# A change to a kernel

A Trainium2 kernel in raw Bass. Each change is traced through the code before it is run; then its result is given, and at the end why.

## The inputs

From the reference program:

~~~python
D_MODEL = 1024
BATCH = 1
SEQ = 512
DEPTH = 2
N_MIXERS = 2
N_MLA = (DEPTH + 1) // 2
N_HGRN = DEPTH // 2
MLA_HEADS = 8
MLA_Q_LORA = 512
MLA_KV_LORA = 256
MLA_NOPE = 128
MLA_ROPE = 64
MLA_V = 128
ROPE_BASE = 10000.0
ATTN_BLOCK = 128
HGRN_HEADS = 8
HGRN_DK = D_MODEL // HGRN_HEADS
HGRN_DV = D_MODEL // HGRN_HEADS
HGRN_CHUNK = 32
D_FF = 4 * D_MODEL
EPS = 1e-6
DEPTH_2 = 1
HEAD_DIM = 64
DSA_HEADS = 16
DSA_KV_DIM = 64
IDX_HEADS = 8
IDX_DIM = 32
DSA_TOPK = 256
NSA_HEADS = 16
NSA_KV_HEADS = 2
NSA_GROUP = NSA_HEADS // NSA_KV_HEADS
CMP_BLOCK = 32
CMP_STRIDE = 16
SEL_BLOCK = 64
SEL_TOPN = 4
WINDOW = 512
SSD_INNER = 2 * D_MODEL
SSD_HEAD_DIM = 64
SSD_HEADS = SSD_INNER // SSD_HEAD_DIM
SSD_GROUPS = 4
SSD_HPG = SSD_HEADS // SSD_GROUPS
SSD_STATE = 128
SSD_CONV_DIM = SSD_INNER + 2 * SSD_GROUPS * SSD_STATE
CONV_WIDTH = 4
SSD_CHUNK = 128
D_FF_2 = 4 * D_MODEL
Q_BLOCK = 128
NEG = -1e30
D_IN = sum(IN_SPLITS)
_drawn_inputs = setup_inputs
def setup_inputs(seed=0):
    out = dict(first_inputs(seed))
    for name, value in second_inputs(seed + 1).items():
        if name != "x":
            out[name + "_2"] = value
    return out
def setup_inputs(seed=0):
    import zlib
    import numpy as np
    out = dict(_drawn_inputs(seed))
    spreads = {}
    factors = {'hgrn_lb_logits': 8.0,
     'norm1_g_2': 6.174,
     'dsa_q_norm_2': 8.0,
     'dsa_k_norm_2': 8.0,
     'nsa_q_norm_2': 8.0,
     'nsa_k_norm_2': 8.0,
     'nsa_cmp_pos_2': 8.0,
     'ssd_conv_b_2': 8.0,
     'ssd_d_2': 8.0,
     'ssd_norm_g_2': 8.0,
     'norm2_g_2': 4.874}
    for name, (base, spread) in spreads.items():
        noise = np.random.default_rng([zlib.crc32(name.encode()), seed]).standard_normal(out[name].shape)
        drawn = base * np.exp(spread * noise) if base else spread * noise
        out[name] = jnp.asarray(drawn.astype(out[name].dtype))
    for name, factor in factors.items():
        out[name] = (out[name] * factor).astype(out[name].dtype)
    return out
~~~

## The kernel

This version passes the check below. Parts that the changes do not touch are left out, as marked.

~~~python
from contextlib import ExitStack
import numpy as np
import concourse.bass as bass
from concourse import mybir
P = 128
F32 = mybir.dt.float32
F32R = mybir.dt.float32r
I32 = mybir.dt.int32
ALU = mybir.AluOpType
ACT = mybir.ActivationFunctionType
AX_X = mybir.AxisListType.X
T = 512
D = 1024
NT = D // P
QT = T // P
RING = 4
BLK = 8
# ... lines 18 to 20 left out
TOPK = 128
# ... lines 22 to 29 left out
GRPS, HPG = 4, 8
# ... lines 31 to 45 left out
FIRST = {}
N_BLOCKS = 0
for _name, _n in COUNTS:
    FIRST[_name] = N_BLOCKS
    N_BLOCKS += _n
SPLITS = [(FIRST["mlp0_up0"], FIRST["nsa_cmp"]), (FIRST["nsa_out"], N_BLOCKS)]
def is_split(b):
    return any(lo <= b < hi for lo, hi in SPLITS)
# ... lines 54 to 114 left out
class Memory:
    def __init__(self, nc, ctx):
# ... lines 117 to 120 left out
        self.ring = sb("ring", RING, BLK * P)
# ... lines 122 to 124 left out
        self.sq = sb("sq", 2, T)
        self.ssum = sb("ssum", T)
        self.root = sb("root", 96)
        self.inv = sb("inv", 96)
        def at(name, place, *free, dt=F32):
            return nc.alloc_sbuf_tensor_at(name, [P, *free], dt, offset=START + 4 * place)
# ... lines 131 to 141 left out
        self.a_lo = at("a_lo", 28672, NT, T, dt=F32R)
# ... lines 143 to 145 left out
        tiles = lambda x: x.rearrange("p s (b t) -> p (s b) t", t=T)
        self.in_hi, self.in_lo = tiles(self.ring_hi), tiles(self.ring_lo)
        self.ps = ctx.enter_context(nc.psum_tensor("ps", [P, 8 * T], F32))
    def sem(self, name):
        if name not in self.sem_of:
            self.sem_of[name] = self.new_sem(name)
        return self.sem_of[name]
    def past(self, name, kind):
        names = list(NORMS)
        return sum(NORMS[n][KINDS.index(kind)] for n in names[:names.index(name)])
    def norm_bank(self, name):
        return self.bank(6 if name.startswith("norm_") else 7)
    def bank(self, b, rows=slice(0, P)):
        return self.ps[rows, b * T:(b + 1) * T]
    def t(self, name, n, rows=slice(0, P), at=0):
        return self.tab[rows, TABS[name] + at:TABS[name] + at + n]
    def c(self, name, k=0, rows=slice(0, P)):
        return self.col[rows, COLS[name] + k:COLS[name] + k + 1]
# ... lines 164 to 172 left out
def stream_weights(sp, M, wall, blocks):
    for u in range(RING):
        sp.dma_start(M.ring[:, u, :], wall[u]).then_inc(M.sem(f"weights_in{u}"), 16)
    def load(b, i=None):
        step = 0 if i is None else i * RING
        if is_split(b - RING):
            sp.wait_ge(M.sem("blocks_split"), step + (splits_before(b - RING) + 1))
        else:
            sp.wait_ge(M.sem("blocks_used"), step + (b - RING + 1))
        src = wall[b] if i is None else wall[bass.ds(step + b, 1), :, :].rearrange("a p n -> (a p) n")
        sp.dma_start(M.ring[:, b % RING, :], src).then_inc(M.sem(f"weights_in{b % RING}"), 16)
    edges = sorted({RING, blocks} | {e + RING for pair in SPLITS for e in pair if e + RING < blocks})
    for start, end in zip(edges, edges[1:]):
# ... lines 186 to 190 left out
        for b in range(start + turns * RING, end):
            load(b)
# ... lines 193 to 222 stand in the diff
def block_tile(M, b, j):
    return M.ring[:, b % RING, j * P:(j + 1) * P]
def wait_block(pe, M, b, i=None, step=0):
    need = 16 * (b // RING + 1)
    pe.wait_ge(M.sem(f"weights_in{b % RING}"), need if i is None else i * (16 * step // RING) + need)
def gemm_pe(pe, M, name, tiles, per_tile, rhs, unroll, banks=4, looped=True, first_wait=None):
    used, free = M.sem("blocks_used"), M.sem(f"{name}_free")
    def tile(i, u):
        pe.wait_ge(free, u + 1 if i is None else i * unroll + (u + 1))
        for blk in range(per_tile):
            b = FIRST[name] + u * per_tile + blk
            wait_block(pe, M, b, i, unroll * per_tile)
# ... lines 235 to 250 left out
    pe.matmul(out, w_hi, hi, start=start, stop=False)
    pe.matmul(out, w_hi, lo, start=False, stop=False)
    return pe.matmul(out, w_lo, hi, start=False, stop=stop)
def gemm_split_pe(pe, M, name, tiles, per_tile, hi, lo, unroll, banks=4, first_wait=None, looped=True):
    used, free = M.sem("blocks_used"), M.sem(f"{name}_free")
    def tile(i, u, wait=None):
        pe.wait_ge(free, u + 1 if i is None else i * unroll + (u + 1))
        for blk in range(per_tile):
            b = FIRST[name] + u * per_tile + blk
            wait_split(pe, M, b, i, unroll * per_tile)
# ... lines 261 to 266 left out
    for u in range(unroll if looped else tiles):
        tile(None, u, first_wait if u == 0 else None)
    if looped:
# ... lines 270 to 283 stand in the diff
                tile(i, u)
    else:
        for u in range(tiles):
            tile(None, u)
def gemm_ready(eng, M, name, tiles, banks):
    eng.wait_ge(M.sem(f"{name}_free"), banks + tiles)
def norm_act(act, M, name, src, n, dim):
    for k in range(n):
        if k >= 2:
            act.wait_ge(M.sem("norm_summed"), k - 1 + M.past(name, "summed"))
        act.activation(M.sq[:, k % 2, :], src(k), ACT.Square).then_inc(M.sem("norm_squared"), 1)
    norm_act_root(act, M, name, dim)
def norm_act_root(act, M, name, dim):
    act.wait_ge(M.sem("norm_total"), 1 + M.past(name, "total"))
    act.activation(M.root[:, 0:QT], M.norm_bank(name)[:, 0:QT], ACT.Sqrt, bias=M.eps, scale=1.0 / dim)\
       .then_inc(M.sem("norm_root"), 1)
def norm_total_pe(pe, M, bank, src, first=True, last=True):
# ... lines 301 to 309 left out
    pe.wait_ge(M.sem("norm_summed"), n + M.past(name, "summed"))
# ... lines 311 to 318 left out
        dve.wait_ge(M.sem("norm_squared"), k + 1 + M.past(name, "squared"))
        if k == 0:
            dve.tensor_copy(M.ssum[:, :], M.sq[:, 0, :]).then_inc(M.sem("norm_summed"), 1)
# ... lines 322 to 324 left out
               .then_inc(M.sem("norm_summed"), 1)
# ... lines 326 to 364 left out
def att_divide_dve(dve, M, A, V, n, base, gate=None):
# ... lines 366 to 385 left out
    for at, n_col in ((0, 512), (512, 384), (1024, 384)):
        c = act.activation(V.pt[:, at:at + n_col], M.ps[:, 3 * T + at:3 * T + at + n_col], ACT.Copy)
    c.then_inc(M.sem(f"{A}_kept"), 1)
def att_out_pe(pe, M, A, V, n, base, values, bank, rows=slice(0, P)):
# ... lines 390 to 396 left out
        p0, at = M.carve(at, 1280)
        p1, at = M.carve(at, 1280)
        self.p = [p0, p1]
        self.pt, at = M.carve(at, 1408)
        self.top, at = M.carve(at, 2, QT)
        self.ntop, at = M.carve(at, 2, QT)
        self.sum, at = M.carve(at, 2, QT)
        self.inv, at = M.carve(at, 2, QT)
        self.end = at
def tile_at(buf, t):
# ... lines 407 to 429 stand in the diff
        b = M.big
# ... lines 431 to 445 left out
def rope_angles_dve(dve, M, R):
# ... lines 447 to 451 left out
    for out, quarter in ((R.ra, 0.0), (R.rb, 0.25)):
# ... lines 453 to 462 left out
        dve.tensor_scalar(R.rest, R.rest, quarter * TURN, PI, ALU.add, ALU.min)
# ... lines 464 to 477 stand in the diff
def rope_swap_act(act, R, src):
    act.activation(R.ra, src, ACT.Copy)
# ... lines 480 to 496 left out
        b, at = FIRST["mla_rope"] + pair // 2, 4 * (pair % 2)
# ... lines 498 to 502 left out
            mm.then_inc(M.sem("blocks_used"), 1)
# ... lines 504 to 516 left out
        mm.then_inc(M.sem("blocks_used"), 1)
# ... lines 518 to 547 left out
        act.wait_ge(M.sem("blocks_used"), FIRST["mla_rope"] + pair // 2 + 1)
# ... lines 549 to 551 left out
        act.wait_ge(M.sem("blocks_used"), FIRST["mla_heads"] + h + 1)
# ... lines 553 to 567 left out
def mla_dve(dve, M, R):
# ... lines 569 to 584 left out
    for h in range(MLA_H):
# ... lines 586 to 592 stand in the diff
def split_before(name):
    names = list(SPLIT_NORMS)
    return sum(SPLIT_NORMS[n] for n in names[:names.index(name)])
def split_norm_dve(dve, M, name, src, gain, hi, lo, before=None):
    def scale(k):
# ... lines 598 to 615 left out
def split_input_dve(dve, M, name, gain, lo, before=None):
    split_norm_dve(dve, M, name, lambda k: M.h[:, k, :], gain, lambda k: M.a_hi[:, k, :], lambda k: lo[:, k, :], before)
# ... lines 618 to 624 left out
def mlp_pe(pe, M, name, norm, a_lo):
    for part in range(2):
        if part:
            gemm_ready(pe, M, f"{name}_down0", NT, 2)
        gemm_split_pe(pe, M, f"{name}_up{part}", HALF, 1, lambda k: M.a_hi[:, k, :], lambda k: a_lo[:, k, :], 4,
                      first_wait=None if part else wait_scaled(pe, M, norm))
        pe.wait_ge(M.sem(f"{name}_hidden"), HALF * (part + 1) + 2)
        gemm_split_pe(pe, M, f"{name}_down{part}", NT, 2, lambda k: M.hid_hi[:, k, :], lambda k: M.hid_lo[:, k, :],
                      2, banks=2)
# ... lines 634 to 639 stand in the diff
        return act.activation(M.sq[:, u % 2, :], M.bank(u % 4), ACT.Relu)
    gemm_out(act, M, f"{name}_up{part}", HALF, 1, 4, 4, move, given=(part == 0))
def hidden_dve(dve, M, name, part):
    if part == 0:
        dve.drain().then_inc(M.sem(f"{name}_hidden"), 2)
    else:
        dve.wait_ge(M.sem("blocks_used"), FIRST[f"{name}_up1"])
    with dve.Fori(0, HALF // 4) as i:
        for u in range(4):
            dve.wait_ge(M.sem(f"{name}_up{part}_free"), i * 4 + (u + 5))
            dve.tensor_tensor(M.ssum[:, :], M.sq[:, u % 2, :], M.sq[:, u % 2, :], ALU.mult)
# ... lines 651 to 656 stand in the diff
def mlp_act(act, M, name, norm):
    mlp_input_act(act, M, name, norm)
    down = f"{name}_down1"
    hidden_act(act, M, name, 0)
# ... lines 661 to 685 stand in the diff
    def __init__(self, M):
        b = M.big
        (self.sq, self.f, self.sg, self.v, self.k, self.logf, self.b, self.d_ref, self.d_last,
# ... lines 689 to 696 left out
        small = lambda n, k=1: M.extra[:, 3, 8 * n:8 * (n + k)]
# ... lines 698 to 705 stand in the diff
    t = [R.tmp[:, n, :] for n in range(5)]
    dve.tensor_tensor(t[0], l0, l1, ALU.max)
# ... lines 708 to 715 stand in the diff
    dve.drain()
# ... lines 717 to 727 left out
def hgrn_pe(pe, M, R):
    used = M.sem("blocks_used")
    readers = ["hg_banks_free", "hg_banks_free", "hg_v", "hg_gate_free"]
    def project(j, i, ahead, between=None):
        b = FIRST["hgrn_heads"] + 4 * ahead + j
        pe.wait_ge(M.sem("blocks_split"), i * 4 + (splits_before(b) + 1))
# ... lines 734 to 822 left out
        act.wait_ge(M.sem("blocks_used"), i * 4 + (FIRST["hgrn_heads"] + 4 * ahead + 3))
# ... lines 824 to 828 left out
        act.wait_ge(M.sem("blocks_used"), i * 4 + (FIRST["hgrn_heads"] + 4 * (ahead + 1)))
# ... lines 830 to 838 left out
        act.activation(R.e_neg, R.d_ref, ACT.Exp, scale=-1.0).then_inc(M.sem("hg_exp"), 1)
# ... lines 840 to 863 left out
def hgrn_dve(dve, M, R):
# ... lines 865 to 869 left out
    def front(i, ahead):
# ... lines 871 to 877 left out
        dve.wait_ge(M.sem("hg_logf"), i + (ahead + 1))
# ... lines 879 to 884 left out
        dve.wait_ge(M.sem("hg_exp"), i * 4 + (4 * ahead + 2))
        dve.tensor_tensor(R.q_rel, R.sq, R.e_ref, ALU.mult)
        dve.tensor_tensor(R.k_rel, R.k, R.e_neg, ALU.mult)
        dve.drain().then_inc(M.sem("hg_rel"), 1)
# ... lines 889 to 894 stand in the diff
        dve.drain().then_inc(M.sem("hg_gate_free"), 1)
    def body(i, nxt):
# ... lines 897 to 922 left out
        split_dve(dve, R.norm, tile_at(R.y_hi, i), tile_at(R.y_lo, i)).then_inc(M.sem("hg_y_split"), 1)
# ... lines 924 to 927 left out
# ... lines 928 to 934 stand in the diff
SCALE_64 = 0.125
def head_norms_pe(pe, M, name, n):
    for k in range(n):
        pe.wait_ge(M.sem("norm_squared"), k + 1 + M.past(name, "squared"))
# ... lines 939 to 941 left out
        mm.then_inc(M.sem("norm_summed"), 1)
    pe.wait_ge(M.sem("norm_inverse"), 1 + M.past(name, "inverse"))
    for k in range(n):
        if k >= 2:
            pe.wait_ge(M.sem("norm_scaled"), k - 1 + M.past(name, "scaled"))
# ... lines 947 to 951 left out
    for k, src in enumerate(srcs):
        if k >= 2:
            act.wait_ge(M.sem("norm_summed"), k - 1 + M.past(name, "summed"))
        act.activation(M.sq[:, k % 2, :], src, ACT.Square).then_inc(M.sem("norm_squared"), 1)
    n = len(srcs)
    act.wait_ge(M.sem("norm_summed"), n + M.past(name, "summed"))
# ... lines 958 to 963 left out
    for k, (src, gain) in enumerate(zip(srcs, gains)):
# ... lines 965 to 968 left out
class Pairs:
    def __init__(self, M, name, unroll, q, att, staged, kinds, y, more=None):
        self.more = more
        self.name, self.unroll, self.q, self.att, self.staged, self.kinds, self.y = \
# ... lines 973 to 981 left out
    def stage_pool(self, pool, M):
        A, per, each = self.name, len(self.units), len(self.units) // self.unroll
# ... lines 984 to 997 left out
    def pe(self, pe, M, extra=None):
        A, V, per = self.name, self.att, len(self.units)
# ... lines 1000 to 1007 left out
        def turn(i, nxt):
            for n, (u, half, kind) in enumerate(self.units):
# ... lines 1010 to 1015 left out
                first = kind == 0
                if extra and kind == 0:
                    extra(i, u, half, bank)
                    first = False
# ... lines 1020 to 1030 left out
    def act(self, act, M):
        A, V, per = self.name, self.att, len(self.units)
# ... lines 1033 to 1044 left out
    def dve(self, dve, M, gate=None):
        A, V, per = self.name, self.att, len(self.units)
# ... lines 1047 to 1066 left out
    used, blocks = M.sem("blocks_used"), 1 + per_tile
# ... lines 1068 to 1083 left out
def branch_out_act(act, M, name, per_tile, unroll):
    with act.Fori(0, NT // unroll) as i:
        for u in range(unroll):
            act.wait_ge(M.sem(f"{name}_free"), i * unroll + (u + 1))
            act.wait_ge(M.sem("blocks_used"), i * (unroll * (1 + per_tile)) + FIRST[name] + u * (1 + per_tile) + 1)
            act.activation(M.sq[:, u % 2, :], M.bank(2 * (u % 2)), ACT.Sigmoid).then_inc(M.sem("gates_ready"), 1)
def branch_out_dve(dve, M, name, per_tile, unroll, before, first=False, last=False):
    dve.drain().then_inc(M.sem(f"{name}_free"), 2)
# ... lines 1092 to 1097 stand in the diff
            m = tile_at(M.m, t)
            if first:
                dve.tensor_tensor(m, M.bank(2 * (u % 2) + 1), M.sq[:, u % 2, :], ALU.mult)
            else:
                dve.tensor_tensor(M.ssum[:, :], M.bank(2 * (u % 2) + 1), M.sq[:, u % 2, :], ALU.mult)
# ... lines 1103 to 1108 stand in the diff
    dve.wait_ge(M.sem(f"{name}_y"), PAIRS)
    for k in range(NT):
        split_dve(dve, y[:, k, :], M.hid_hi[:, k, :], M.hid_hi[:, NT + k, :]).then_inc(M.sem("y_split"), 1)
def branch_of_pairs_pe(pe, M, name, before):
    branch_out_pe(pe, M, f"{name}_out", M.hid_hi[:, 0:NT, :], M.hid_hi[:, NT:2 * NT, :], 1, 2,
                  lambda blk: pe.wait_ge(M.sem("y_split"), before + NT))
# ... lines 1115 to 1126 left out
        self.mask, at = M.carve(self.att.end, 1280)
        self.staged, at = M.carve(at, 4, T)
        self.iw, at = M.carve(at, QT, 8)
        self.best, at = M.carve(at, 8)
# ... lines 1131 to 1133 left out
    used, free = M.sem("blocks_used"), M.sem("dsa_in_free")
# ... lines 1135 to 1146 left out
    for n, src in enumerate((R.value_t, R.proj[:, 5, :])):
# ... lines 1148 to 1166 left out
        act.wait_ge(M.sem("blocks_used"), FIRST["dsa_in"] + t + 1)
# ... lines 1168 to 1199 left out
def dsa_ready_dve(dve, M, R):
    dve.memset(R.ikz, 0.0)
# ... lines 1202 to 1207 stand in the diff
        s = R.mask[:, CAUSAL_AT[i]:CAUSAL_AT[i] + S_LEN[i]]
# ... lines 1209 to 1214 left out
            n += 1
# ... lines 1216 to 1221 stand in the diff
# ... lines 1222 to 1225 left out
                   [M.c("dsa_k")] + [M.c("dsa_q")] * 8)
# ... lines 1227 to 1245 stand in the diff
assert T <= 512, "the window of 512 tokens holds all keys up to the query"
class Nsa:
# ... lines 1248 to 1262 left out
        self.masks, at = M.carve(self.att.end, 2, 1280)
        self.staged, at = M.carve(at, 2, T)
        self.pt_staged, at = M.carve(at, 2, 2 * P)
        self.vcmp, at = M.carve(at, 4, 32)
        self.vz, at = M.carve(at, QT, P)
        self.gates, at = M.carve(at, 48, QT)
        self.imp, at = M.carve(at, 8, SEL_N)
        self.z, at = M.carve(at, 8, 36)
        self.rank, at = M.carve(at, 64)
        self.gt, at = M.carve(at, 8, 64)
        self.eq, at = M.carve(at, 8, 64)
        self.scores, at = M.carve(at, 8, SEL_N)
        self.top, at = M.carve(at, 16)
        self.sum, at = M.carve(at, 16)
        self.part, at = M.carve(at, P)
# ... lines 1278 to 1280 left out
    def stage_pt(self, pool, i, u):
        for half in range(2):
            at = i * (2 * P) + (8 * P * half + u * P)
            src = self.pt_flat[:, at:at + P] if isinstance(i, int) else self.pt_flat[:, bass.ds(at, P)]
            pool.tensor_copy(self.pt_staged[:, half, u * P:(u + 1) * P], src)
def nsa_pe(pe, M, R):
    used = M.sem("blocks_used")
# ... lines 1288 to 1295 left out
                mm = pe.matmul(M.bank(4 + n)[:, 0:NCMP], block_tile(M, FIRST["nsa_cmp"] + b, 2 * j + n),
                               src[:, l, :], start=(l == 0), stop=(l == 31))
        mm.then_inc(used, 1)
    gemm_ready(pe, M, "nsa_in", 15, 4)
    for n, src in enumerate((R.vs, R.vw, R.ng)):
# ... lines 1301 to 1332 left out
def nsa_act(act, M, R):
# ... lines 1334 to 1338 left out
    act.wait_ge(M.sem("blocks_used"), FIRST["nsa_cmp"] + 8)
# ... lines 1340 to 1355 left out
    for n in range(4):
        act.wait_ge(M.sem("nsa_cmp_less_top"), n + 1)
        act.activation(R.p[:, n, :], R.p[:, n, :], ACT.Exp).then_inc(M.sem("nsa_cmp_exp"), 1)
# ... lines 1359 to 1363 left out
def nsa_dve(dve, M, R):
    dve.memset(R.kcmp, 0.0)
    dve.memset(R.vcmp, 0.0)
# ... lines 1367 to 1372 stand in the diff
        for part in range(2):
            at = COLS["cmp_pos"] + 32 * n + 16 * part
            pos = M.col[:, at:at + 16].unsqueeze(2).broadcast_to([P, 16, NCMP])
# ... lines 1376 to 1381 stand in the diff
    wide = lambda x: x.unsqueeze(2).broadcast_to([P, 16, 32])
    four = lambda x: x.unsqueeze(1).broadcast_to([P, 4, P])
# ... lines 1384 to 1394 left out
    for n in range(4):
# ... lines 1396 to 1409 left out
        part = R.part.rearrange("p (i n) -> p i n", n=32)
# ... lines 1411 to 1422 left out
    for r in range(8):
        own = R.imp[:, r, :].unsqueeze(2).broadcast_to([P, 8, 8])
        other = R.imp[:, r, :].unsqueeze(1).broadcast_to([P, 8, 8])
        square = lambda x: x.rearrange("p (a b) -> p a b", b=8)
# ... lines 1427 to 1429 left out
    dve.tensor_tensor(R.eq, R.eq, M.t("before", 64).unsqueeze(1).broadcast_to([P, 8, 64]), ALU.mult)
# ... lines 1431 to 1446 left out
        at = i * 2 + (16 * (kind + 1) + 8 * half + u)
# ... lines 1448 to 1450 left out
def input_norm_pe(pe, M, name):
    for k in range(NT):
        pe.wait_ge(M.sem("norm_squared"), k + 1 + M.past(name, "squared"))
        mm = norm_total_pe(pe, M, M.norm_bank(name), M.sq[:, k % 2, :], first=(k == 0), last=(k == NT - 1))
        mm.then_inc(M.sem("norm_summed"), 1)
# ... lines 1456 to 1468 stand in the diff
def input_norm_dve(dve, M, name, gain):
    norm_dve_root(dve, M, name)
    scale_dve(dve, M, name, lambda k: M.h[:, k, :], lambda k: M.a[:, k, :], gain, NT)
STEPS = 10
N_STATE = QT - 1
class Ssd:
    def __init__(self, M):
        tiles = [M.big[:, n, :] for n in range(16)]
        at = 0
        for _ in range(21):
# ... lines 1479 to 1481 left out
        self.conv = [take(6), take(6)]
# ... lines 1483 to 1503 left out
    used = M.sem("blocks_used")
# ... lines 1505 to 1553 left out
        bank = 6 if pair % 2 == 0 else 3
# ... lines 1555 to 1568 left out
    for n, src in enumerate((R.acum, R.dt)):
# ... lines 1570 to 1596 left out
def ssd_act(act, M, R):
    def project(g, s):
        n = STEPS * g + s + 1
        if s < 6:
            act.wait_ge(M.sem("ssd_conv"), 6 * g + s + 1)
            src = R.conv[g % 2][s]
        else:
            act.wait_ge(M.sem("blocks_used"), FIRST["ssd_in"] + n + 1)
            src = M.bank(n % 2)
# ... lines 1606 to 1610 left out
    def mix(g, s):
# ... lines 1612 to 1614 left out
        if 1 <= s <= 8:
# ... lines 1616 to 1618 left out
            act.activation(R.c_dec[e % 2], M.bank(4 + e % 2), ACT.Exp).then_inc(M.sem("ssd_exp_c"), 1)
            act.activation(R.decay[e % 2], R.decay[e % 2], ACT.Exp).then_inc(M.sem("ssd_decay"), 1)
    def squares(s):
        for k in ssd_squares(s):
            act.wait_ge(M.sem("ssd_y"), k + 1)
            if k >= 2:
# ... lines 1625 to 1632 stand in the diff
    for n, dst in enumerate((R.acol, R.dtc)):
        act.activation(dst, M.bank(2 + n).rearrange("p (c x) -> p c x", c=QT)[:, :, 0:32], ACT.Copy)
    act.drain().then_inc(M.sem("ssd_dt_kept"), 1)
    project(0, 2)
# ... lines 1637 to 1643 stand in the diff
    for g in range(GRPS):
        for s in range(STEPS):
# ... lines 1646 to 1662 left out
def ssd_dve(dve, M, R):
    dve.drain().then_inc(M.sem("ssd_free"), 2)
    r32 = slice(0, 32)
    def project(g, s):
        n = STEPS * g + s + 1
        if s < 6:
            dve.wait_ge(M.sem("blocks_used"), FIRST["ssd_in"] + n + 1)
            tile = 4 * g + s if s < 4 else (16 + g if s == 4 else 20 + g)
            w = [M.c("conv_w", 24 * k + tile) for k in range(4)]
            out, src = R.conv[g % 2][s], M.bank(n % 2)
            dve.tensor_scalar(out, src, w[3], M.c("conv_b", tile), ALU.mult, ALU.add)
            dve.drain()
            for back in (1, 2, 3):
                dve.scalar_tensor_tensor(out=out[:, back:T], in0=src[:, 0:T - back], scalar=w[3 - back],
                                         in1=out[:, back:T], op0=ALU.mult, op1=ALU.add)
# ... lines 1678 to 1688 stand in the diff
    def states(g):
# ... lines 1690 to 1727 left out
    def sums(s):
        for k in ssd_squares(s):
            dve.wait_ge(M.sem("norm_squared"), k + 1 + M.past("ssd_norm", "squared"))
# ... lines 1731 to 1734 left out
            dve.drain().then_inc(M.sem("norm_summed"), 1)
# ... lines 1736 to 1746 left out
    dve.memset(R.dt, 0.0)
# ... lines 1748 to 1756 stand in the diff
    dve.drain()
# ... lines 1758 to 1779 left out
    dve.wait_ge(M.sem("ssd_last"), 1)
# ... lines 1781 to 1787 stand in the diff
        for s in range(STEPS):
# ... lines 1789 to 1801 left out
    def scale():
        split_norm_dve(dve, M, "ssd_norm", lambda k: R.y[:, k, :], lambda k: M.c("ssd_norm", k),
                       lambda k: M.hid_lo[:, k, :], lambda k: M.hid_hi[:, k, :])
# ... lines 1805 to 1816 stand in the diff
            x = R.conv[g % 2][s]
            pool.tensor_tensor(x, x, R.sig[n % 2], ALU.mult).then_inc(M.sem("ssd_x"), 1)
    def mix(g, s):
# ... lines 1820 to 1828 left out
        if 1 <= s <= 8:
            e = s - 1
            pool.wait_ge(M.sem("ssd_exp_c"), 8 * g + e + 1)
# ... lines 1832 to 1838 stand in the diff
        for s in range(STEPS):
            if s != 1:
                mix(g, s)
            if g + 1 < GRPS:
# ... lines 1843 to 1859 stand in the diff
    mlp_input_act(act, M, "ff", "norm_5")
    for part in range(2):
# ... lines 1862 to 1877 stand in the diff
        dsa = Dsa(M)
# ... lines 1879 to 1882 left out
        def _(sp):
# ... lines 1884 to 1890 left out
        def _(pool):
# ... lines 1892 to 1909 stand in the diff
        @block.tensor
        def _(pe):
# ... lines 1912 to 1926 left out
        def _(act):
# ... lines 1928 to 1943 left out
        def _(dve):
            dve.wait_ge(M.sem("inputs_in"), 64)
# ... lines 1946 to 1951 stand in the diff
            norm_dve_root(dve, M, "norm_2")
            split_input_dve(dve, M, "norm_2", lambda k: M.c("gains", 32 + k), M.a_lo)
# ... lines 1954 to 1969 left out
def lay_weights(v):
    wall = np.zeros((N_BLOCKS, P, BLK * P), np.float32)
    def put(name, tiles):
        n = dict(COUNTS)[name]
        tiles = np.asarray(tiles)
# ... lines 1975 to 1977 left out
    def put_mlp(name, up, down):
        up, down = pack(up).reshape(2, -1, P, P), pack(down).reshape(NT, 2, -1, P, P)
        for part in range(2):
# ... lines 1981 to 2078 left out
~~~

## The check

Each version is built for the chip and then run in the instruction-level simulator with its race detector on. The run must end, and the outputs must be finite and agree with the reference within bounds. A version can fail by a data race, a semaphore race, a deadlock, NaN or inf, wrong values, a read of memory that it has not written, or a refusal by the build. The simulator fills memory that was never written with NaN and refuses most reads of bytes that still belong to an earlier tile.

## Change 1, to the kernel above

~~~diff
--- before.py
+++ after.py
@@ -193,30 +193,38 @@
     for u in range(RING):
         sp.wait_ge(M.sem(f"weights_in{u}"), 16 * len(range(u, blocks, RING)))
 def split_slot(M, b):
-    if b < FIRST["dsa_in"]:
+    if b < FIRST["dsa_in"] or b >= FIRST["ff_up0"]:
         return M.ring_hi[:, b % RING, :], M.ring_lo[:, b % RING, :], RING
     return M.ring2_hi[:, b % 2, :], M.ring2_lo[:, b % 2, :], 2
-def split_block(pool, M, b, i=None, step=0, fresh=False):
-    ones = M.t("ones", P).unsqueeze(1).broadcast_to([P, BLK, P])
-    tiles = lambda x: x.rearrange("p (k c) -> p k c", c=P)
-    hi, lo, slots = split_slot(M, b)
-    wait_block(pool, M, b, i, step)
+def load_high(pool, M, b, i=None, step=0, fresh=False):
+    hi, _, slots = split_slot(M, b)
+    at = 0 if i is None else i * step
     if not fresh:
-        pool.wait_ge(M.sem("blocks_used"), (0 if i is None else i * step) + (b - slots + 1))
-    pool.tensor_tensor(tiles(hi), tiles(M.ring[:, b % RING, :]), ones, ALU.mult)
-    pool.drain()
-    pool.tensor_tensor(lo, M.ring[:, b % RING, :], hi.bitcast(F32), ALU.subtract)
-    pool.drain().then_inc(M.sem("blocks_split"), 1)
-def split_weights(pool, M, lo, hi):
+        pool.wait_ge(M.sem("blocks_used"), at + (b - slots + 1))
+    src = wall_block(M, b, i, step)
+    pool.dma_start(hi, src).then_inc(M.sem(f"high_in{b % RING}"), 16)
+def wall_block(M, b, i, step):
+    if i is None:
+        return M.wall[b]
+    return M.wall[bass.ds(i * step + b, 1), :, :].rearrange("a p n -> (a p) n")
+def high_count(b):
+    return sum(is_split(n) for n in range(b % RING, b + 1, RING))
+def high_weights(pool, M, lo, hi):
     turns = (hi - lo) // RING
     if turns > 1:
         with pool.Fori(0, turns) as i:
             for u in range(RING):
-                split_block(pool, M, lo + u, i, RING)
+                load_high(pool, M, lo + u, i, RING)
     else:
         turns = 0
     for b in range(lo + turns * RING, hi):
-        split_block(pool, M, b)
+        load_high(pool, M, b)
+def rest_block(dve, M, b, i=None, step=0):
+    hi, lo, _ = split_slot(M, b)
+    wait_block(dve, M, b, i, step)
+    need = 16 * high_count(b)
+    dve.wait_ge(M.sem(f"high_in{b % RING}"), need if i is None else i * (16 * step // RING) + need)
+    dve.tensor_tensor(lo, M.ring[:, b % RING, :], hi.bitcast(F32), ALU.subtract).then_inc(M.sem("blocks_split"), 1)
 def wait_split(pe, M, b, i=None, step=0):
     count = splits_before(b) + 1
     pe.wait_ge(M.sem("blocks_split"), count if i is None else i * step + count)
@@ -270,14 +278,20 @@
         with pe.Fori(1, tiles // unroll) as i:
             for u in range(unroll):
                 tile(i, u)
-def gemm_out(eng, M, name, tiles, per_tile, unroll, banks, move, looped=True, given=False):
+def gemm_out(eng, M, name, tiles, per_tile, unroll, banks, move, looped=True, given=False, ahead=None):
     used, free = M.sem("blocks_used"), M.sem(f"{name}_free")
     if not given:
         eng.drain().then_inc(free, banks)
     def tile(i, u):
-        done = FIRST[name] + (u + 1) * per_tile
+        first = FIRST[name] + u * per_tile
+        done = first + per_tile
+        for blk in range(per_tile - 1):
+            if ahead:
+                ahead(first + blk, i, unroll * per_tile)
         eng.wait_ge(used, done if i is None else i * (unroll * per_tile) + done)
         move(u if i is None else i * unroll + u, u).then_inc(free, 1)
+        if ahead:
+            ahead(done - 1, i, unroll * per_tile)
     if looped:
         with eng.Fori(0, tiles // unroll) as i:
             for u in range(unroll):
@@ -407,23 +421,24 @@
     if isinstance(t, int):
         return buf[:, t, :]
     return buf[:, bass.ds(t, 1), :].rearrange("p a b -> p (a b)")
-def to_m_act(act, M, name, per_tile, unroll, banks):
+def to_m_act(act, M, name, per_tile, unroll, banks, ahead=None):
     squared, summed = M.sem("norm_squared"), M.sem("norm_summed")
     def move(t, u):
         act.wait_ge(summed, t + (1 + M.past(name, "summed")))
         act.activation(M.sq[:, u % 2, :], M.bank(u % banks), ACT.Square).then_inc(squared, 1)
         return act.activation(tile_at(M.m, t), M.bank(u % banks), ACT.Copy)
-    gemm_out(act, M, name, NT, per_tile, unroll, banks, move)
+    gemm_out(act, M, name, NT, per_tile, unroll, banks, move, looped=False, ahead=ahead)
     norm_act_root(act, M, name, D)
-def to_m_dve(dve, M, name):
+def to_m_dve(dve, M, name, ahead=None):
     squared, summed = M.sem("norm_squared"), M.sem("norm_summed")
     dve.memset(M.ssum[:, :], 0.0)
     dve.drain().then_inc(summed, 2)
-    with dve.Fori(0, NT // 2) as i:
-        for u in range(2):
-            dve.wait_ge(squared, i * 2 + (u + 1) + M.past(name, "squared"))
-            dve.tensor_tensor(M.ssum[:, :], M.ssum[:, :], M.sq[:, u, :], ALU.add)
-            dve.drain().then_inc(summed, 1)
+    for t in range(NT):
+        dve.wait_ge(squared, t + 1 + M.past(name, "squared"))
+        dve.tensor_tensor(M.ssum[:, :], M.ssum[:, :], M.sq[:, t % 2, :], ALU.add)
+        dve.drain().then_inc(summed, 1)
+        if ahead:
+            ahead(FIRST[name] + t, None, 0)
     norm_dve_root(dve, M, name)
 class Mla:
     def __init__(self, M):
@@ -464,14 +479,19 @@
         dve.drain()
         dve.tensor_scalar(out, R.rest, -PI, None, ALU.max)
         dve.drain()
-    dve.nop().then_inc(M.sem("rope_angles"), 1)
+    dve.nop().then_inc(M.sem("small_ready"), 1)
 def rope_tables_act(act, M, R):
-    act.wait_ge(M.sem("rope_angles"), 1)
+    act.wait_ge(M.sem("small_ready"), 1)
     act.activation(R.sin, R.ra, ACT.Sin)
     act.activation(R.cos, R.rb, ACT.Sin)
-    act.drain().then_inc(M.sem("rope_waves"), 1)
+    act.drain().then_inc(M.sem("small_done"), 1)
+def mla_ahead(eng, M, split):
+    def ahead(b, i, step):
+        if b >= FIRST["mla_o"] + 5:
+            split(eng, M, b + 3)
+    return ahead
 def rope_sign_dve(dve, M, R):
-    dve.wait_ge(M.sem("rope_waves"), 1)
+    dve.wait_ge(M.sem("small_done"), 1)
     dve.tensor_scalar(R.sin, R.sin, M.c("sign"), None, ALU.mult)
     dve.memset(R.krz, 0.0)
     dve.drain()
@@ -586,7 +606,7 @@
         att_divide_dve(dve, M, "mla", R.att, h, 0)
         if h + 1 < MLA_H:
             att_mask_dve(dve, M, "mla", R.att, h + 1, 0, mask, MLA_SCALE)
-    to_m_dve(dve, M, "mla_o")
+    to_m_dve(dve, M, "mla_o", mla_ahead(dve, M, rest_block))
     add_norm_dve(dve, M, "mla_o", lambda k: M.c("gains", 8 + k))
 HALF = 16
 SPLIT_NORMS = {"norm_1": 8, "norm_2": 8, "norm_3": 8, "norm_4": 8, "ssd_norm": 16, "norm_5": 8}
@@ -634,6 +654,8 @@
 def mlp_norm_pe(pe, M, name, norm, a_lo):
     input_norm_pe(pe, M, norm)
     mlp_pe(pe, M, name, norm, a_lo)
+def rest_ahead(dve, M):
+    return lambda b, i, step: rest_block(dve, M, b + split_slot(M, b)[2], i, step)
 def hidden_act(act, M, name, part):
     def move(t, u):
         act.wait_ge(M.sem(f"{name}_hidden"), t + (HALF * part + 1))
@@ -651,6 +673,7 @@
             dve.drain()
             split_dve(dve, M.ssum[:, :], tile_at(M.hid_hi, i * 4 + u), tile_at(M.hid_lo, i * 4 + u))\
                 .then_inc(M.sem(f"{name}_hidden"), 1)
+            rest_block(dve, M, FIRST[f"{name}_up{part}"] + u + RING, i, 4)
 def mlp_input_act(act, M, name, norm):
     act.drain().then_inc(M.sem(f"{name}_up0_free"), 4)
     split_input_act(act, M, norm)
@@ -661,25 +684,45 @@
     gemm_out(act, M, f"{name}_down0", NT, 2, 2, 2,
              lambda t, u: act.activation(tile_at(M.m, t), M.bank(u % 2), ACT.Copy))
     hidden_act(act, M, name, 1)
-    with act.Fori(0, NT // 2) as i:
+    def square(i, u):
+        act.wait_ge(M.sem(f"{down}_free"), u + 3 if i is None else i * 2 + (u + 3))
+        act.activation(M.sq[:, u % 2, :], tile_at(M.m, u if i is None else i * 2 + u), ACT.Square)\
+           .then_inc(M.sem("norm_squared"), 1)
+    with act.Fori(0, NT // 2 - 1) as i:
         for u in range(2):
-            act.wait_ge(M.sem(f"{down}_free"), i * 2 + (u + 3))
-            act.activation(M.sq[:, u, :], tile_at(M.m, i * 2 + u), ACT.Square).then_inc(M.sem("norm_squared"), 1)
+            square(i, u)
+    for u in (NT - 2, NT - 1):
+        square(None, u)
     norm_act_root(act, M, f"{name}_down", D)
 def mlp_dve(dve, M, name, gain):
     down = f"{name}_down1"
     hidden_dve(dve, M, name, 0)
+    with dve.Fori(0, HALF // 4) as i:
+        for u in range(4):
+            rest_block(dve, M, FIRST[f"{name}_down0"] + u + RING, i, 4)
     hidden_dve(dve, M, name, 1)
     dve.memset(M.ssum[:, :], 0.0)
     dve.drain().then_inc(M.sem(f"{down}_free"), 2)
-    with dve.Fori(0, NT // 2) as i:
+    def add(i, u):
+        at = lambda n, per: n if i is None else i * per + n
+        dve.wait_ge(M.sem("blocks_used"), at(FIRST[down] + 2 * (u + 1), 4))
+        m = tile_at(M.m, at(u, 2))
+        dve.tensor_tensor(m, m, M.bank(u % 2), ALU.add).then_inc(M.sem(f"{down}_free"), 1)
+        dve.wait_ge(M.sem("norm_squared"), at(u + 1 + M.past(f"{name}_down", "squared"), 2))
+        dve.tensor_tensor(M.ssum[:, :], M.ssum[:, :], M.sq[:, u % 2, :], ALU.add)
+        dve.drain().then_inc(M.sem("norm_summed"), 1)
+    with dve.Fori(0, NT // 2 - 1) as i:
         for u in range(2):
-            dve.wait_ge(M.sem("blocks_used"), i * 4 + (FIRST[down] + 2 * (u + 1)))
-            m = tile_at(M.m, i * 2 + u)
-            dve.tensor_tensor(m, m, M.bank(u), ALU.add).then_inc(M.sem(f"{down}_free"), 1)
-            dve.wait_ge(M.sem("norm_squared"), i * 2 + (u + 1) + M.past(f"{name}_down", "squared"))
-            dve.tensor_tensor(M.ssum[:, :], M.ssum[:, :], M.sq[:, u, :], ALU.add)
-            dve.drain().then_inc(M.sem("norm_summed"), 1)
+            for blk in range(2):
+                rest_block(dve, M, FIRST[down] + 2 * u + blk + RING, i, 4)
+            add(i, u)
+    for u in (NT - 2, NT - 1):
+        if name == "mlp0":
+            for blk in range(2):
+                rest_block(dve, M, FIRST[down] + 2 * u + blk + RING)
+        else:
+            rest_block(dve, M, FIRST["dsa_in"] + u - (NT - 2))
+        add(None, u)
     norm_dve_root(dve, M, f"{name}_down")
     add_norm_dve(dve, M, f"{name}_down", gain)
 class Hgrn:
@@ -698,8 +741,8 @@
         self.lb, self.one_lb = small(0), small(1)
         self.tmp = small(2, 5).rearrange("p (n c) -> p n c", c=8)
 def hgrn_bounds_act(act, M, R):
-    act.wait_ge(M.sem("hg_logits"), 1)
-    act.activation(R.tmp[:, 1:3, :], R.tmp[:, 1:3, :], ACT.Exp).then_inc(M.sem("hg_logits_exp"), 1)
+    act.wait_ge(M.sem("small_ready"), 2)
+    act.activation(R.tmp[:, 1:3, :], R.tmp[:, 1:3, :], ACT.Exp).then_inc(M.sem("small_done"), 1)
 def hgrn_bounds_dve(dve, M, R):
     l0 = M.col[:, COLS["lb"]:COLS["lb"] + 8]
     l1 = M.col[:, COLS["lb"] + 8:COLS["lb"] + 16]
@@ -708,8 +751,8 @@
     dve.drain()
     dve.tensor_tensor(t[1], l0, t[0], ALU.subtract)
     dve.tensor_tensor(t[2], l1, t[0], ALU.subtract)
-    dve.drain().then_inc(M.sem("hg_logits"), 1)
-    dve.wait_ge(M.sem("hg_logits_exp"), 1)
+    dve.drain().then_inc(M.sem("small_ready"), 1)
+    dve.wait_ge(M.sem("small_done"), 2)
     dve.tensor_tensor(t[3], t[1], t[2], ALU.add)
     dve.drain()
     dve.reciprocal(t[4], t[3])
@@ -889,6 +932,8 @@
         dve.wait_ge(M.sem("hg_exp"), i * 4 + (4 * ahead + 4))
         dve.tensor_tensor(R.k_dec, R.k, R.e_last, ALU.mult)
         dve.drain().then_inc(M.sem("hg_dec"), 1)
+        for j in range(4):
+            rest_block(dve, M, FIRST["hgrn_heads"] + 4 * (ahead + 1) + j, None if isinstance(i, int) else i, 4)
     def front_rest():
         dve.tensor_tensor(R.q_dec, R.sq, R.e_b, ALU.mult)
         dve.tensor_tensor(R.gate, R.sg, M.bank(3), ALU.mult)
@@ -928,7 +973,7 @@
     with dve.Fori(0, 7) as i:
         body(i, True)
     body(7, False)
-    to_m_dve(dve, M, "hgrn_o")
+    to_m_dve(dve, M, "hgrn_o", rest_ahead(dve, M))
     add_norm_dve(dve, M, "hgrn_o", lambda k: M.c("gains", 40 + k))
 LOWER, UPPER = slice(0, 64), slice(64, P)
 HALVES = (LOWER, UPPER)
@@ -1092,6 +1137,8 @@
     before()
     with dve.Fori(0, NT // unroll) as i:
         for u in range(unroll):
+            for blk in range(per_tile):
+                rest_block(dve, M, FIRST[name] + u * (1 + per_tile) + blk + 2, i, unroll * (1 + per_tile))
             dve.wait_ge(M.sem("gates_ready"), i * unroll + (u + 1 + NT * BRANCHES.index(name)))
             dve.wait_ge(M.sem("blocks_used"), i * (unroll * (1 + per_tile)) + FIRST[name] + (u + 1) * (1 + per_tile))
             t = i * unroll + u
@@ -1103,6 +1150,7 @@
                 dve.drain()
                 dve.tensor_tensor(m, m, M.ssum[:, :], ALU.add)
             dve.drain().then_inc(M.sem(f"{name}_free"), 1)
+            rest_block(dve, M, FIRST[name] + u * (1 + per_tile) + per_tile + 2, i, unroll * (1 + per_tile))
             if last:
                 split_dve(dve, m, tile_at(M.in_hi, t), tile_at(M.in_lo, t)).then_inc(M.sem("mix_split"), 1)
 def split_y_dve(dve, M, name, y):
@@ -1202,6 +1250,8 @@
     dve.tensor_copy(R.mask[:, 0:P], M.t("causal", P))
     dve.drain().then_inc(M.sem("zeroed"), 1)
 def dsa_dve(dve, M, R):
+    for t in range(6):
+        rest_block(dve, M, FIRST["dsa_in"] + t + 2)
     dve.wait_ge(M.sem("dsa_iw"), 1)
     n = 0
     for i in range(1, QT):
@@ -1216,6 +1266,9 @@
     for i in range(1, QT):
         s = R.mask[:, CAUSAL_AT[i]:CAUSAL_AT[i] + S_LEN[i]]
         for r in range(TOPK // 8):
+            n = TOPK // 8 * (i - 1) + r
+            if n % 4 == 0 and n // 4 < 8:
+                rest_block(dve, M, FIRST["dsa_in"] + 8 + n // 4)
             dve.max(R.best, s)
             dve.drain()
             dve.match_replace(s, R.best, s, TAKEN)
@@ -1227,19 +1280,17 @@
     R.pairs.dve(dve, M)
     branch_out_dve(dve, M, "dsa_out", 1, 2, lambda: split_y_dve(dve, M, "dsa", R.y), first=True)
 def dsa_pool(pool, M, R):
-    first = FIRST["dsa_in"]
-    pool.wait_ge(M.sem("mlp1_hidden"), 2 * HALF + 2)
-    pool.wait_ge(M.sem("blocks_used"), FIRST["mlp1_down1"])
-    for b in range(2):
-        split_block(pool, M, first + b, fresh=True)
+    for k in range(2):
+        pool.wait_ge(M.sem("blocks_used"), FIRST["dsa_in"] + k - RING + 1)
+        load_high(pool, M, FIRST["dsa_in"] + k, fresh=True)
     rows = M.residual.rearrange("(k p) t -> p k t", p=P)
     for n in range(2):
         tiles = slice(4 * n, 4 * n + 4)
         pool.wait_ge(M.sem("norm_added"), 4 * n + 4 + M.past("mlp1_down", "added"))
         pool.dma_start(rows[:, tiles, :], M.h[:, tiles, :]).then_inc(M.sem(f"residual_out{n}"), 16)
-    split_weights(pool, M, first + 2, FIRST["dsa_out"])
+    high_weights(pool, M, FIRST["dsa_in"] + 2, FIRST["dsa_out"] + 2)
     pairs_pool(pool, M, R.pairs, "dsa_norm", 9)
-    split_weights(pool, M, FIRST["dsa_out"], FIRST["nsa_in"])
+    high_weights(pool, M, FIRST["dsa_out"] + 2, FIRST["nsa_in"])
 def pairs_pool(pool, M, pairs, normed, n):
     pool.wait_ge(M.sem("norm_scaled"), n + M.past(normed, "scaled"))
     pairs.stage_pool(pool, M)
@@ -1367,6 +1418,8 @@
     dve.memset(R.vz, 0.0)
     dve.memset(R.z, 0.0)
     dve.drain().then_inc(M.sem("zeroed"), 1)
+    for t in range(13):
+        rest_block(dve, M, FIRST["nsa_in"] + t + 2)
     dve.wait_ge(M.sem("nsa_in_free"), 4 + 2)
     for n, (src, dst) in enumerate(((R.kc, R.kin), (R.vc, R.vin))):
         tok = src.rearrange("p (n l) -> p l n", l=16)
@@ -1376,6 +1429,8 @@
             dve.tensor_tensor(dst[:, 16 * part:16 * part + 16, :], tok[:, :, part:part + NCMP], pos, ALU.add)
     dve.drain().then_inc(M.sem("nsa_windows"), 1)
     dve.wait_ge(M.sem("nsa_turned_kept"), 1)
+    for k in range(2):
+        rest_block(dve, M, FIRST["nsa_out"] + k)
     head_norms_dve(dve, M, "nsa_norm", [R.kcmp, R.ks, R.kw] + [R.q[:, k, :] for k in range(8)],
                    [M.c("nsa_k", k) for k in range(3)] + [M.c("nsa_q")] * 8)
     rows16 = lambda x: x.rearrange("p (g n) -> p g n", n=32)
@@ -1456,13 +1511,15 @@
     norm_root_pe(pe, M, name)
 def wait_scaled(pe, M, name):
     return lambda k: pe.wait_ge(M.sem("norm_scaled"), k + 1 + M.past(name, "scaled"))
-def input_norm_act(act, M, name, after):
+def input_norm_act(act, M, name, after, fill=None):
     for k in range(NT):
         if after:
             act.wait_ge(M.sem("norm_added"), k + 1 + M.past(after, "added"))
         if k >= 2:
             act.wait_ge(M.sem("norm_summed"), k - 1 + M.past(name, "summed"))
         act.activation(M.sq[:, k % 2, :], M.h[:, k, :], ACT.Square).then_inc(M.sem("norm_squared"), 1)
+    if fill:
+        fill()
     act.wait_ge(M.sem("norm_summed"), NT + M.past(name, "summed"))
     act.activation(M.root[:, 0:QT], M.norm_bank(name)[:, 0:QT], ACT.Sqrt, bias=M.eps, scale=1.0 / D)\
        .then_inc(M.sem("norm_root"), 1)
@@ -1625,8 +1682,8 @@
                 act.wait_ge(M.sem("norm_summed"), k - 1 + M.past("ssd_norm", "summed"))
             act.activation(M.sq[:, k % 2, :], R.y[:, k, :], ACT.Square).then_inc(M.sem("norm_squared"), 1)
     act.activation(R.a[0:32, 0:1], M.c("a_log", rows=slice(0, 32)), ACT.Exp).then_inc(M.sem("ssd_a"), 1)
-    act.wait_ge(M.sem("ssd_abs"), 1)
-    act.activation(R.conv[1][1][0:32, :], R.conv[1][1][0:32, :], ACT.Exp, scale=-1.0).then_inc(M.sem("ssd_abs_exp"), 1)
+    act.wait_ge(M.sem("small_ready"), 3)
+    act.activation(R.conv[1][1][0:32, :], R.conv[1][1][0:32, :], ACT.Exp, scale=-1.0).then_inc(M.sem("small_done"), 1)
     project(0, 0)
     project(0, 1)
     act.wait_ge(M.sem("ssd_dt_turned"), 1)
@@ -1637,7 +1694,7 @@
     act.wait_ge(M.sem("ssd_last"), 1)
     act.activation(R.chunk_decay.rearrange("p c h -> p (c h)"), M.bank(4)[:, 0:P], ACT.Exp)\
        .then_inc(M.sem("ssd_chunk_decay"), 1)
-    act.wait_ge(M.sem("ssd_to_end_log"), 1)
+    act.wait_ge(M.sem("small_ready"), 4)
     act.activation(R.to_end, R.to_end, ACT.Exp).then_inc(M.sem("ssd_to_end"), 1)
     for s in range(3, STEPS):
         project(0, s)
@@ -1678,11 +1735,13 @@
                 dve.drain()
             dve.nop().then_inc(M.sem("ssd_conv"), 1)
             dve.nop().then_inc(M.sem("ssd_free"), 1)
+            rest_block(dve, M, FIRST["ssd_in"] + n + 2)
         else:
             dve.wait_ge(M.sem("ssd_sig"), n)
             dve.tensor_tensor(R.gate[g % 2][s - 6], M.bank(n % 2), R.sig[n % 2], ALU.mult)
             dve.drain().then_inc(M.sem("ssd_gate"), 1)
             dve.nop().then_inc(M.sem("ssd_free"), 1)
+            rest_block(dve, M, FIRST["ssd_in"] + n + 2)
     heads = lambda x: x.rearrange("p (h d) -> p h d", d=64)
     def by_head(x, c, g):
         return x[:, c, 8 * g:8 * g + 8].unsqueeze(2).broadcast_to([P, 8, 64])
@@ -1748,9 +1807,10 @@
     dve.wait_ge(M.sem("blocks_used"), FIRST["ssd_in"] + 1)
     dve.tensor_scalar(xa, M.bank(0, r32), M.c("dt_bias", rows=r32), None, ALU.add)
     dve.drain().then_inc(M.sem("ssd_free"), 1)
+    rest_block(dve, M, FIRST["ssd_in"] + 2)
     dve.scalar_tensor_tensor(out=ab, in0=xa, scalar=-1.0, in1=xa, op0=ALU.mult, op1=ALU.max)
-    dve.drain().then_inc(M.sem("ssd_abs"), 1)
-    dve.wait_ge(M.sem("ssd_abs_exp"), 1)
+    dve.drain().then_inc(M.sem("small_ready"), 1)
+    dve.wait_ge(M.sem("small_done"), 3)
     dve.tensor_scalar(t_, ab, 2.0, None, ALU.add)
     dve.drain()
     dve.reciprocal(s_, t_)
@@ -1781,7 +1841,7 @@
     flat = lambda x: x.rearrange("p c h -> p (c h)")
     dve.wait_ge(M.sem("ssd_chunk_decay"), 1)
     dve.tensor_tensor(flat(R.to_end), M.bank(4)[:, 0:P], flat(R.acol), ALU.subtract)
-    dve.drain().then_inc(M.sem("ssd_to_end_log"), 1)
+    dve.drain().then_inc(M.sem("small_ready"), 1)
     for s in range(3, STEPS):
         project(0, s)
     for g in range(GRPS):
@@ -1805,12 +1865,10 @@
     branch_out_dve(dve, M, "ssd_out", 2, 4, scale, last=True)
 def ssd_pool(pool, M, R):
     heads = lambda x: x.rearrange("p (h d) -> p h d", d=64)
-    def split(n):
-        split_block(pool, M, FIRST["ssd_in"] + n)
     def project(g, s):
         n = STEPS * g + s + 3
-        if n <= STEPS * GRPS:
-            split(n)
+        if n <= STEPS * GRPS + 2:
+            load_high(pool, M, FIRST["ssd_in"] + n)
         if s < 6:
             n = STEPS * g + s + 1
             pool.wait_ge(M.sem("ssd_sig"), n)
@@ -1832,7 +1890,7 @@
             pool.tensor_tensor(R.c_dec[e % 2], R.c_dec[e % 2], R.conv[g % 2][5], ALU.mult)\
                 .then_inc(M.sem("ssd_c_dec"), 1)
     for n in range(3):
-        split(n)
+        load_high(pool, M, FIRST["ssd_in"] + n)
     for s in range(STEPS):
         project(0, s)
     for g in range(GRPS):
@@ -1843,17 +1901,17 @@
                 project(g + 1, s)
             if s == 1:
                 mix(g, s)
-    split_weights(pool, M, FIRST["ssd_out"], FIRST["mix_out"])
-def to_h_dve(dve, M, name, per_tile, unroll, banks):
+    high_weights(pool, M, FIRST["ssd_out"] + 2, FIRST["mix_out"])
+def to_h_dve(dve, M, name, per_tile, unroll, banks, looped=True, ahead=None):
     def move(t, u):
         h = tile_at(M.h, t)
         return dve.tensor_tensor(h, h, M.bank(u % banks), ALU.add)
-    gemm_out(dve, M, name, NT, per_tile, unroll, banks, move)
+    gemm_out(dve, M, name, NT, per_tile, unroll, banks, move, looped=looped, ahead=ahead)
 def tail_pe(pe, M):
     pe.wait_ge(M.sem("ssd_out_free"), NT + 2)
     pe.wait_ge(M.sem("mix_split"), NT)
     gemm_split_pe(pe, M, "mix_out", NT, 1, lambda k: M.in_hi[:, k, :], lambda k: M.in_lo[:, k, :], 4)
-    mlp_norm_pe(pe, M, "ff", "norm_5", M.in_lo)
+    mlp_norm_pe(pe, M, "ff", "norm_5", M.a_lo)
 def tail_act(act, M):
     gemm_ready(act, M, "mix_out", NT, 4)
     input_norm_act(act, M, "norm_5", None)
@@ -1862,16 +1920,26 @@
         hidden_act(act, M, "ff", part)
 def tail_dve(dve, M):
     dve.wait_ge(M.sem("residual_in"), 16)
-    to_h_dve(dve, M, "mix_out", 1, 4, 4)
+    def ahead(b, i, step):
+        if b + 2 < FIRST["ff_up0"]:
+            rest_block(dve, M, b + 2)
+    to_h_dve(dve, M, "mix_out", 1, 4, 4, looped=False, ahead=ahead)
+    for k in range(RING):
+        rest_block(dve, M, FIRST["ff_up0"] + k)
     norm_dve_root(dve, M, "norm_5")
-    split_input_dve(dve, M, "norm_5", lambda k: M.c("norm2", k), M.in_lo)
-    for part in range(2):
-        hidden_dve(dve, M, "ff", part)
-        to_h_dve(dve, M, f"ff_down{part}", 2, 2, 2)
+    split_input_dve(dve, M, "norm_5", lambda k: M.c("norm2", k), M.a_lo)
+    hidden_dve(dve, M, "ff", 0)
+    to_h_dve(dve, M, "ff_down0", 2, 2, 2, ahead=rest_ahead(dve, M))
+    hidden_dve(dve, M, "ff", 1)
+    def ahead(b, i, step):
+        if b + RING < N_BLOCKS:
+            rest_block(dve, M, b + RING)
+    to_h_dve(dve, M, "ff_down1", 2, 2, 2, looped=False, ahead=ahead)
 def program(nc, wall, cols, tabs, pos, x, out, residual):
     with ExitStack() as ctx:
         M = Memory(nc, ctx)
         M.residual = residual
+        M.wall = wall
         M.eps = EPS
         mla = Mla(M)
         hgrn = Hgrn(M)
@@ -1892,18 +1960,23 @@
             pool.wait_ge(M.sem("inputs_in"), 64)
             pool.wait_ge(M.sem("mla_y_free"), MLA_H)
             for b in range(RING):
-                split_block(pool, M, FIRST["mlp0_up0"] + b, fresh=True)
-            split_weights(pool, M, FIRST["mlp0_up0"] + RING, FIRST["dsa_in"])
+                load_high(pool, M, FIRST["mlp0_up0"] + b, fresh=True)
+            high_weights(pool, M, FIRST["mlp0_up0"] + RING, FIRST["dsa_in"])
             dsa_pool(pool, M, dsa)
-            split_weights(pool, M, FIRST["nsa_in"], FIRST["nsa_cmp"])
+            high_weights(pool, M, FIRST["nsa_in"], FIRST["nsa_cmp"])
+            high_weights(pool, M, FIRST["nsa_out"], FIRST["nsa_out"] + 2)
             pool.wait_ge(M.sem("nsa_cmp_kept"), 4)
             pairs_pool(pool, M, nsa.pairs, "nsa_norm", 11)
-            split_weights(pool, M, FIRST["nsa_out"], FIRST["ssd_in"])
+            high_weights(pool, M, FIRST["nsa_out"] + 2, FIRST["ssd_in"])
             ssd_pool(pool, M, ssd)
             pool.wait_ge(M.sem("blocks_used"), FIRST["mix_out"] - 2)
             pool.dma_start(M.h[:, :, :], residual.rearrange("(k p) t -> p k t", p=P))\
                 .then_inc(M.sem("residual_in"), 16)
-            split_weights(pool, M, FIRST["mix_out"], N_BLOCKS)
+            high_weights(pool, M, FIRST["mix_out"], FIRST["ff_up0"])
+            pool.wait_ge(M.sem("blocks_used"), FIRST["ff_up0"])
+            for k in range(RING):
+                load_high(pool, M, FIRST["ff_up0"] + k, fresh=True)
+            high_weights(pool, M, FIRST["ff_up0"] + RING, N_BLOCKS)
             pool.wait_ge(M.sem("ff_down1_free"), NT + 2)
             pool.dma_start(out.rearrange("(k p) t -> p k t", p=P), M.h[:, :, :]).then_inc(M.sem("out_done"), 16)
             pool.wait_ge(M.sem("out_done"), 16)
@@ -1946,6 +2019,7 @@
             input_norm_dve(dve, M, "norm_0", lambda k: M.c("gains", k))
             rope_angles_dve(dve, M, mla)
             mla_dve(dve, M, mla)
+            rest_block(dve, M, FIRST["mlp0_up0"] + 3)
             norm_dve_root(dve, M, "norm_1")
             split_input_dve(dve, M, "norm_1", lambda k: M.c("gains", 16 + k), M.a_lo)
             mlp_dve(dve, M, "mlp0", lambda k: M.c("gains", 24 + k))
~~~

### Trace

1. The hunks, in order.
- Splitting: `load_high` on the Pool queue fills `hi` by DMA (sem `high_in{b%4}`). `rest_block` on DVE computes `lo` and increments `blocks_split`. `split_slot` sends blocks from `ff_up0` on to `ring_hi`/`ring_lo`, 4 slots.
- `gemm_out`, `to_m_act`, `to_m_dve`: `ahead` hook, some loops unrolled.
- `rope_angles`, `rope_waves`, `hg_logits`, `hg_logits_exp`, `ssd_abs`, `ssd_abs_exp`, `ssd_to_end_log` become `small_ready` and `small_done`.
- - `mla_ahead`, `rest_ahead`, `hidden_dve`, `mlp_dve`, Hgrn `front`, `branch_out_dve`, `dsa_dve`, `nsa_dve`, ssd `project`: `rest_block` calls.
- `dsa_pool`, `ssd_pool`, program pool: `load_high` schedules.
- Tail: norm_5 low part moves from `in_lo` to `a_lo`; `M.wall` is set. `fill` defaults to None.

2. Is the DMA legal? `pool.dma_start(hi, src)` goes from the wall to the tile that the subtraction views with `bitcast(F32)`. The Trainium skill (DMA: Bandwidth & Descriptors) says that a float32r destination always casts and that a cast needs the GpSimd queue. The queue is Pool, so this is allowed. The old form rounded through a multiply by ones; the new one relies on the cast, and `lo` is taken from whatever `hi` holds.

3. Can `rest_block` overwrite a `lo` that PE still reads? It waits for `high_in`, and Pool issued that DMA, unless the load is `fresh`, only after `blocks_used >= b - slots + 1`. The old user of the slot is finished, so the chain Pool, DMA, DVE covers `lo`. After a split block the fp32 ring slot is reloaded only on `blocks_split`, incremented by the subtraction itself on completion.

4. Can two DMAs meet on one `high_in`? Block b+4 has the same semaphore. With 4 slots its DMA waits for `blocks_used >= b+1`; with 2 slots for b+3. Use of b follows its split, hence DVE's wait. At the change of ring, `dsa_in + k - RING + 1` asks that block dsa_in+k-4 is used. At the tail `blocks_used >= FIRST["ff_up0"]` is stronger. `16*high_count(b)` gives the full count, and a loop adds 16·step/4: 16 for step 4, 48 for step 12. Twelve blocks are three per semaphore. The counts agree.

5. Does each split block come exactly once and in order? mla_o: t=5,6,7 give b+3 = mlp0_up0+0,1,2, then an explicit +3. `hidden_dve` part 0: u+4+4i, i=0..3, gives up0+4..15 and down0+0..3. The next loop gives down0+4..15 and up1+0..3. Part 1 gives up1+4..15 and down1+0..3. The down1 loop with three trips gives +4..15. For mlp0, u=6,7 give +16..19, the first four of hgrn_heads. `front` with ahead=0 gives heads+4..7; seven trips with ahead=1 give +8..35, which are 32 blocks of heads and hgrn_o+0..3. `to_m_dve` gives hgrn_o+4..7 and mlp1_up0+0..3. mlp1 ends with dsa_in+0,1.

6. Later parts. dsa_in: 2..7, then n=0,4,..,28 gives 8..15. If dsa_in has 14 blocks, the last two are dsa_out+0,1, which `branch_out_dve` needs since it starts at +2; the pool range `FIRST["dsa_out"] + 2` fits that. The count line is left out. dsa_out gives up to +17 = nsa_in+1; then 13 more reach nsa_in+14 of 15. nsa_out+0,1 are explicit, its loop ends at ssd_in+1. ssd: +2, then n+2 for n=1..40 gives 3..42; 41 blocks leave ssd_out+0,1. Pool loads n up to 42, the same. ssd_out ends with mix_out+0,1, the tail adds 2..7, ff_up0+0..3, then as for the MLP up to `b + RING < N_BLOCKS`.

7. Can DVE block on something that needs DVE? In hidden, `up_free >= i*4+u+5` means tile 4i+u was moved, so its block is used and the next high load can go. In down1, the rests for tile t come before `add(t)`: PE tile t needs free t+1, while 2+t increments have happened. In the last mlp1 trips dsa_in+0 needs block down1+12 used, which is tile 6; free is 8 and PE needs 7.
Hgrn `front` waits for `hg_exp` 4·ahead+4; ACT waited for `blocks_used` FIRST+4(ahead+1) before its `e_neg` exp, so all four blocks are used. That closes.

8. Branch loops: before the gates wait, blk=0 needs the gate block used and blk=1 (ssd) the first value block. PE reaches both with its two free credits. The last rest needs the last block, already waited for. mix_out+0 needs Pool past `blocks_used >= mix_out-2`, which is ssd_out+21 used; the h load is issued without a wait after it. No cycle.

9. ssd: DVE `project(0,0)` increments `ssd_conv` and `ssd_free` before its rest, so ACT's sigmoid and Pool can go on. Pool's load of n+2 stands at the head of its `project(g,s)`. In later groups Pool has `mix(g,s)` before `project(g+1,s)`. Whether DVE's matching mix stands first is in left-out lines 1789 to 1801; nothing printed shows a cycle.

10. Merged semaphores: DVE alone increments `small_ready`: rope 1, logits 2, ssd 3, to_end 4. ACT alone increments `small_done` 1, 2, 3. DVE waits for done k before ready k+1, so no wait can be met by the wrong phase.

11. Aliases in the tail: `in_hi`/`in_lo` are `ring_hi`/`ring_lo`, read by mix_out. ff loads start after all of mix_out is used. norm_5's low part had to leave `in_lo`, now overwritten by ff blocks; both `tail_pe` and `tail_dve` pass `a_lo`. If ring2 lies over `a_lo` (placement left out), its last readers are mix_out matmuls, and DVE writes `a_lo` after norm_5's root, which follows `gemm_ready(mix_out)`.

12. Unrolled moves: `move(u,u)` with u up to 7 uses `u % banks`, `u % 2` and int tiles, all within range. ACT's squares wait for u+3 = 9, 10, which DVE reaches (2+8).

13. Weighing: every split block appears once and in order where counts are printed, and each slot reuse is ordered. The riskiest new access is the `lo` write by DVE, closed by Pool's `blocks_used` wait followed by `high_in`. The remaining risk is a cycle in the left-out ssd ordering, or the rounding of the cast. The forecast is a pass.

Verdict before the run: it passes the check (chance of passing: 75 in 100).

### Result

The version passed the check. It also gave the right result on a Trainium2 chip.

## Why change 1 passed

A near version failed with a semaphore race:

~~~text
SemaphoreRace: Pool (I-333) increments semaphore 108:high_in1 from 672 to 688 and is not ordered after DVE (I-13148)'s wait for it >= 672, which can be met by Pool (I-301) (incremented it to 672) and also by this update: on hardware the wait may pass after either.
~~~

From that version to this one:

~~~diff
--- before.py
+++ after.py
@@ -1281,6 +1281,6 @@
     branch_out_dve(dve, M, "dsa_out", 1, 2, lambda: split_y_dve(dve, M, "dsa", R.y), first=True)
 def dsa_pool(pool, M, R):
-    pool.wait_ge(M.sem("blocks_used"), FIRST["mlp1_down1"])
     for k in range(2):
+        pool.wait_ge(M.sem("blocks_used"), FIRST["dsa_in"] + k - RING + 1)
         load_high(pool, M, FIRST["dsa_in"] + k, fresh=True)
     rows = M.residual.rearrange("(k p) t -> p k t", p=P)
@@ -1965,7 +1965,8 @@
             dsa_pool(pool, M, dsa)
             high_weights(pool, M, FIRST["nsa_in"], FIRST["nsa_cmp"])
+            high_weights(pool, M, FIRST["nsa_out"], FIRST["nsa_out"] + 2)
             pool.wait_ge(M.sem("nsa_cmp_kept"), 4)
             pairs_pool(pool, M, nsa.pairs, "nsa_norm", 11)
-            high_weights(pool, M, FIRST["nsa_out"], FIRST["ssd_in"])
+            high_weights(pool, M, FIRST["nsa_out"] + 2, FIRST["ssd_in"])
             ssd_pool(pool, M, ssd)
             pool.wait_ge(M.sem("blocks_used"), FIRST["mix_out"] - 2)
~~~

The weak point is `high_in{b % RING}`. Four semaphores serve every high load, while `dsa_in` blocks go to `ring2_hi`, whose slots are free. `fresh=True` skips the slot wait, so slot reuse does not order those first two loads.

The message fixes the place: 672 = 16 · 42. Before `dsa_in` stand 64 + 32 + 8 + 64 = 168 split blocks, 42 per semaphore. So 672 is a load among the last four of `mlp1_down1`, and 688 is a `dsa_in` load. The near version held the latter back only with `pool.wait_ge(M.sem("blocks_used"), FIRST["mlp1_down1"])`. The preceding load of `dsa_in` - 1 already needs `blocks_used` at `dsa_in` - 4, so this wait added nothing. DVE could still be before its wait for 672, and nothing ordered the new load after the DMA that brings the count to 672.

`pool.wait_ge(M.sem("blocks_used"), FIRST["dsa_in"] + k - RING + 1)` makes block `dsa_in` + k - 4 used. PE uses it only after `blocks_split`, which DVE increments after its `high_in` wait, so increment 43 follows the wait for 42. The deciding rule lies behind the message: an increment that an earlier wait did not count, and by which that wait can also be met, must be ordered after that wait or after the increments that the wait counted. The DMA page of the Trainium skill warns likewise about two DMAs in flight on one semaphore.

The trace in hindsight. The forecast was right. Step 4 decided it: it asked whether two DMAs meet on one `high_in` and closed it with the wait on `dsa_in + k - RING + 1`, the line missing in the near version. One sentence of step 9 is false as written: Pool runs `mix(g, s)` before `project(g + 1, s)` for every s except 1, where the code puts `project` first. That slip did not change the forecast. Step 6 counted `nsa_out`+0 and +1 but did not test their order: DVE needs both before `head_norms_dve`, so Pool must load them before `pairs_pool` waits for `norm_scaled`. The passing Pool program does so.

Step 6 rested on unprinted block counts, step 9 on left-out lines and step 11 on an unprinted placement. The simulator pass settles the cycle doubt of steps 9 and 13. The right result on the chip settles the cast of step 2 there.

To carry over. When loads into a new buffer keep sharing a completion semaphore with the old buffer, check that each new increment is ordered after the consumer's wait for the previous one, or after the increments which that wait counted, even where the new slots are free.
